# A change to a kernel

A Trainium2 kernel in Tile for eight cores. Each change is traced through the code before it is run; then its result is given, and at the end why.

## The inputs

From the reference program:

~~~python
D_MODEL = 1024
BATCH = 1
SEQ = 2048
DEPTH = 1
GRID_W = 64
CTX_LEN = 256
D_LRU = 1024
LRU_HEADS = 16
LRU_HEAD_DIM = D_LRU // LRU_HEADS
CONV_WIDTH = 4
CONV_PAD = (2, 1)
LRU_C = 8.0
D_POOL = 512
POOL_WINDOWS = (2, 4, 8, 16)
POOL_GROUP = D_POOL // len(POOL_WINDOWS)
D_FF = 4 * D_MODEL
N_BRANCH = 2
D_IN = 2 * D_LRU + D_POOL + N_BRANCH * D_MODEL
IN_SPLITS = (D_LRU, 2 * D_LRU, 2 * D_LRU + D_POOL)
N_MOD = 6
EPS = 1e-6
kernel_name = "hybrid_rglru_pool_dit_block"
_drawn_inputs = setup_float32
def setup_float32(seed: int = 0) -> dict:
    key = jax.random.key(0)
    ks = jax.random.split(key, 24)
    f32 = jnp.float32
    D, L_ = D_MODEL, DEPTH
    def nrm(k, shape, scale):
        return jax.random.normal(k, shape, f32) * scale
    u = jax.random.uniform(ks[15], (L_, 2, D_LRU), f32, minval=0.9, maxval=0.999)
    return {
        "x": nrm(ks[0], (BATCH, SEQ, D), 1.0),
        "c": nrm(ks[1], (BATCH, D), 1.0),
        "ctx": nrm(ks[2], (BATCH, CTX_LEN, D), 1.0),
        "c_ctx": nrm(ks[3], (D,), 1.0),
        "w_ada": nrm(ks[4], (L_, D, N_MOD * D), 0.5 * D ** -0.5),
        "b_ada": nrm(ks[5], (L_, N_MOD * D), 0.02),
        "norm1_g": 1.0 + nrm(ks[6], (L_, D), 0.05),
        "norm2_g": 1.0 + nrm(ks[7], (L_, D), 0.05),
        "w_in": nrm(ks[8], (L_, D, D_IN), D ** -0.5),
        "conv_w": nrm(ks[9], (L_, CONV_WIDTH, D_LRU), CONV_WIDTH ** -0.5),
        "conv_b": nrm(ks[10], (L_, D_LRU), 0.02),
        "lru_w_r": nrm(ks[11], (L_, 2, LRU_HEADS, LRU_HEAD_DIM, LRU_HEAD_DIM), LRU_HEAD_DIM ** -0.5),
        "lru_b_r": nrm(ks[12], (L_, 2, D_LRU), 0.02),
        "lru_w_i": nrm(ks[13], (L_, 2, LRU_HEADS, LRU_HEAD_DIM, LRU_HEAD_DIM), LRU_HEAD_DIM ** -0.5),
        "lru_b_i": nrm(ks[14], (L_, 2, D_LRU), 0.02),
        "lru_lambda": jnp.log(u) - jnp.log1p(-u),
        "w_lru_out": nrm(ks[16], (L_, D_LRU, D), D_LRU ** -0.5),
        "pool_w": nrm(ks[17], (L_, len(POOL_WINDOWS), POOL_GROUP, POOL_GROUP), POOL_GROUP ** -0.5),
        "pool_scale": 1.0 + nrm(ks[18], (L_, D_POOL), 0.1),
        "w_pool_out": nrm(ks[19], (L_, D_POOL, D), D_POOL ** -0.5),
        "w_o": nrm(ks[20], (L_, D, D), D ** -0.5),
        "mlp_w1": nrm(ks[21], (L_, D, D_FF), D ** -0.5),
        "mlp_w2": nrm(ks[22], (L_, D_FF, D), D_FF ** -0.5),
        "final_g": 1.0 + nrm(ks[23], (D,), 0.05),
    }
def setup_float32(seed=0):
    import zlib
    import numpy as np
    out = dict(_drawn_inputs(seed))
    spreads = {}
    factors = {'ctx': 8.0,
     'c_ctx': 4.294,
     'norm1_g': 3.902,
     'conv_b': 5.538,
     'lru_b_r': 29.634,
     'lru_b_i': 24.97,
     'pool_scale': 3.932,
     'norm2_g': 8.0}
    for name, (base, spread) in spreads.items():
        noise = np.random.default_rng([zlib.crc32(name.encode()), seed]).standard_normal(out[name].shape)
        drawn = base * np.exp(spread * noise) if base else spread * noise
        out[name] = __import__('jax').numpy.asarray(drawn.astype(out[name].dtype))
    for name, factor in factors.items():
        out[name] = (out[name] * factor).astype(out[name].dtype)
    return out
def setup_inputs():
    return {k: jnp.asarray(v).astype(jnp.bfloat16) for k, v in setup_float32(0).items()}
~~~

## The kernel

This version passes the check below.

~~~python
from contextlib import ExitStack
import numpy as np
import concourse.bass as bass
from concourse import mybir
from concourse.libnrt import PhysicalAddress, get_dma_mask_from_physical, logical_to_physical_core_id
from concourse.masks import make_identity
FP = mybir.dt.float32
BF = mybir.dt.bfloat16
AF = mybir.ActivationFunctionType
OP = mybir.AluOpType
ALL = ("core_a", "core_b", "hbm")
GROUPS = [list(range(8))]
P = 128
D = 1024
NK = 8
TOK = 256
CTOK = 32
XT = TOK + CTOK
SEQ = 2048
CTX = 256
NA = CTX + SEQ
WINDOWS = (2, 4, 8, 16)
GRID_W = 64
KB = 1024
def input_shard_spec():
    return {
        "x": (None, ALL, None),
        "ctx": (None, ALL, None),
        "w_ada": (None, None, ALL),
        "b_ada": (None, ALL),
        "conv_w": (None, None, ALL),
        "conv_b": (None, ALL),
        "lru_w_r": (None, None, ALL, None, None),
        "lru_w_i": (None, None, ALL, None, None),
        "lru_b_r": (None, None, ALL),
        "lru_b_i": (None, None, ALL),
        "lru_lambda": (None, None, ALL),
    }
def _pool_tables():
    t = np.arange(GRID_W)
    band = np.zeros((P, 4, P), np.float32)
    inv = np.zeros((P, 4, P), np.float32)
    for g, w in enumerate(WINDOWS):
        lo = np.clip(t - w // 2, 0, GRID_W)
        hi = np.clip(t + w - w // 2, 0, GRID_W)
        for r in range(2):
            for i in range(GRID_W):
                col = r * GRID_W + i
                band[r * GRID_W + lo[i]:r * GRID_W + hi[i], g, col] += 1.0
                band[col, g, col] -= float(hi[i] - lo[i])
                inv[:, g, col] = 1.0 / float(hi[i] - lo[i])
    return band, inv
def kernel(tc, ins, outs):
    nc = tc.nc
    out = outs[0]
    V, S, G, SP = nc.vector, nc.scalar, nc.gpsimd, nc.sync
    def after(inst, *others, cls=mybir.DependencyClass.NoSync):
        for o_ in others:
            if o_ is not None:
                tc.add_manual_dep(inst.ins, o_.ins.name, mybir.DependencyInfo(cls, mybir.DependencyReason.DATA), reason="order")
        return inst
    class T:
        last = None
        @classmethod
        def _next(cls, i):
            after(i, cls.last)
            cls.last = i
            return i
        @classmethod
        def matmul(cls, *a, **k):
            return cls._next(nc.tensor.matmul(*a, **k))
        @classmethod
        def transpose(cls, *a, **k):
            return cls._next(nc.tensor.transpose(*a, **k))
    def behind(inst, *others):
        return after(inst, *others, cls=mybir.DependencyClass.Sync)
    with ExitStack() as es:
        pool = lambda name, bufs=1: es.enter_context(tc.tile_pool(name=name, bufs=bufs))
        const = pool("const")
        wp = pool("wp", 8)
        big = pool("big")
        work = pool("work", 2)
        ps = es.enter_context(tc.tile_pool(name="ps", bufs=2, space=bass.MemoryType.PSUM))
        pt = es.enter_context(tc.tile_pool(name="pt", bufs=2, space=bass.MemoryType.PSUM))
        OL = 0
        OR = 41 * KB
        OS = 61 * KB
        OP1 = OS + 18 * KB
        def at(shape, dt, name, off):
            return big.tile(shape, dt, name=name, offset=int(off))
        def mm():
            return ps.tile([P, 512], FP, name="mm", tag="mm")
        def md():
            return ps.tile([P, 1024], FP, name="md", tag="md")
        def tmp():
            return work.tile([P, 1152], FP, name="tl", tag="tl", bufs=3)
        blk = const.tile([P, 2, 2, P], BF, name="blk")
        ident = const.tile([P, P], BF, name="ident")
        make_identity(nc, ident[:])
        G.memset(blk[:], 0.0)
        mhalf = const.tile([P, 1], FP, name="mhalf")
        V.memset(mhalf[:], -0.5)
        last = [None]
        def load(dst, src, *gates):
            i = after(behind(SP.dma_start(out=dst, in_=src), *gates), last[0])
            last[0] = i
            return i
        c_sb = const.tile([P, 2, 8], BF, name="c_sb")
        x_sb = const.tile([P, 2, D], BF, name="x_sb")
        cx_sb = work.tile([CTOK, D], BF, name="cx_sb", tag="xh")
        b_ada = const.tile([P, 6], BF, name="b_ada")
        g1 = const.tile([P, 8], BF, name="g1")
        ada_w = at([P, 8, 768], BF, "ada_w", OR)
        adav = ins["w_ada"][0].rearrange("(p j) n -> p j n", p=P)
        S.dma_start(out=c_sb[:, 0, :], in_=ins["c"][0, :].rearrange("(p j) -> p j", p=P))
        S.dma_start(out=c_sb[:, 1, :], in_=ins["c_ctx"][:].rearrange("(p j) -> p j", p=P))
        S.dma_start(out=cx_sb[:], in_=ins["ctx"][0])
        for t in range(2):
            load(x_sb[:, t, :], ins["x"][0, t * P:(t + 1) * P, :])
        for q in range(2):
            load(ada_w[:, 4 * q:4 * q + 4], adav[:, 4 * q:4 * q + 4])
        load(b_ada[:], ins["b_ada"][0].rearrange("(g p) -> p g", p=P))
        load(g1[:], ins["norm1_g"][0].rearrange("(k p) -> p k", p=P))
        def wchunk(src, name, *gates):
            t = wp.tile([P, 4096], BF, name=name, tag="w")
            dst = t[:].rearrange("p (k n) -> p k n", k=src.shape[1])
            load(dst, src, *gates)
            return dst
        def wcols(v, lo, name, *gates):
            return wchunk(v[:, :, lo:lo + 512], name, *gates)
        def rows(v):
            return ins[v][0].rearrange("(k p) n -> p k n", p=P)
        win = rows("w_in")
        w_u = [wp.tile([P, 4096], BF, name="w_u0", tag="w")[:].rearrange("p (k n) -> p k n", k=8)]
        load(w_u[0][:, :, 0:256], win[:, :, 0:256])
        thc = const.tile([P, 2, 8], FP, name="thc")
        S.activation(thc[:], c_sb[:], AF.Tanh, scale=0.5)
        sil = const.tile([P, 2, 8], FP, name="sil")
        V.scalar_tensor_tensor(sil[:], thc[:], 1.0, c_sb[:], OP.add, OP.mult)
        silb = const.tile([P, 8, 2], BF, name="silb")
        V.tensor_scalar(silb[:].rearrange("p j s -> p s j"), sil[:], 0.5, None, OP.mult)
        def rstd_of(ss, n, name):
            ms = const.tile([n, 1], FP, name=name + "_ms")
            i = V.tensor_scalar(ms[:], ss, 1.0 / D, 1e-6, OP.mult, OP.add)
            r = const.tile([n, 1], FP, name=name + "_r")
            G.tensor_tensor(r[:], ms[:], mhalf[:n, :], OP.pow)
            return r, i
        xT = at([P, NK, XT], BF, "xT", OS)
        prev = [None]
        def normed(i, src, n):
            sq = work.tile([P, D], BF, name="sq", tag="sq", bufs=1)
            ss = const.tile([n, 1], FP, name=f"ss{i}")
            S.activation(sq[:n, :], src, AF.Square, accum_out=ss[:])
            r, ms_i = rstd_of(ss[:], n, f"n1_{i}")
            after(ms_i, prev[0])
            xh = work.tile([P, D], BF, name="xh", tag="xh")
            prev[0] = V.tensor_scalar(xh[:n, :], src, r[:], None, OP.mult)
            tp = pt.tile([P, NK, P], BF, name="tp", tag="tp")
            for k in range(NK):
                t_i = T.transpose(tp[:, k, :n], xh[:n, k * P:(k + 1) * P], ident[:n, :n])
            dst = xT[:, :, i * P:i * P + n]
            if i == 1:
                S.activation(dst, tp[:, :, :n], AF.Copy)
            else:
                V.tensor_copy(dst, tp[:, :, :n])
            return t_i
        ada_mine = const.tile([P, 6, 2], FP, name="ada_mine")
        pa = md()
        def ada_mms(q, prev_i):
            for g in range(6):
                for j in range(4):
                    i = T.matmul(pa[:, 512 * q + 2 * g:512 * q + 2 * g + 2], lhsT=ada_w[:, 4 * q + j, g * P:(g + 1) * P], rhs=silb[:, 4 * q + j, :],
                                 start=j == 0, stop=j == 3)
            return i
        t0 = normed(0, x_sb[:, 0, :], P)
        a0 = ada_mms(0, t0)
        t1 = normed(1, x_sb[:, 1, :], P)
        a1 = ada_mms(1, t1)
        t2 = normed(2, cx_sb[:], CTOK)
        ada_half = const.tile([P, 6, 2], FP, name="ada_half")
        half_done = V.tensor_tensor(ada_half[:], pa[:, 0:12].rearrange("p (g s) -> p g s", s=2), b_ada[:].unsqueeze(2).broadcast_to([P, 6, 2]), OP.add)
        ada_done = V.tensor_tensor(ada_mine[:], pa[:, 512:524].rearrange("p (g s) -> p g s", s=2), ada_half[:], OP.add)
        ada = const.tile([P, 6, NK, 2], FP, name="ada")
        ada_r = ada[:].rearrange("p m k s -> p (m k s)").rearrange("p (r f) -> p r f", r=8)
        with tc.collective(replica_groups=GROUPS, shared_outs=[ada_r], sems=1) as cc:
            (recv,) = cc.sems
            inc = cc.remote_dma_broadcast_einops(ada_r, ada_mine[:].rearrange("p g s -> p (g s)"), remote_sem=recv, repeat="R p f -> S p R f")
            ada_got = cc.wait_inc(recv, inc, acquire=[ada_r])
        load(w_u[0][:, :, 256:512], win[:, :, 256:512], half_done)
        w_u.append(wcols(win, 512, "w_u1"))
        w_p = wcols(win, 2048, "w_p")
        w_g = [wcols(win, 1024, "w_g0")]
        g2 = const.tile([P, 8], BF, name="g2")
        convw = const.tile([P, 4], BF, name="convw")
        convb = const.tile([P, 1], BF, name="convb")
        br = const.tile([P, 2, 2], BF, name="br")
        lam = const.tile([P, 2], BF, name="lam")
        psc = const.tile([P, 4], BF, name="psc")
        band = const.tile([P, 4, P], BF, name="band")
        inv = const.tile([P, 4, P], FP, name="inv")
        poolw = const.tile([P, 4, P], BF, name="poolw")
        fg = const.tile([P, D], BF, name="fg")
        load(convw[:], ins["conv_w"][0].rearrange("k p -> p k"))
        load(convb[:], ins["conv_b"].rearrange("o p -> p o"))
        load(br[:, 0, :], ins["lru_b_r"][0].rearrange("d p -> p d"))
        load(br[:, 1, :], ins["lru_b_i"][0].rearrange("d p -> p d"))
        load(lam[:], ins["lru_lambda"][0].rearrange("d p -> p d"))
        for gi, nm in enumerate(("lru_w_r", "lru_w_i")):
            for h in range(2):
                load(blk[64 * h:64 * h + 64, gi, :, 64 * h:64 * h + 64], ins[nm][0, :, h].rearrange("d i o -> i d o"))
        load(psc[:], ins["pool_scale"][0].rearrange("(k p) -> p k", p=P))
        load(g2[:], ins["norm2_g"][0].rearrange("(k p) -> p k", p=P))
        def scaled(m, gain, name):
            t = const.tile([P, NK, 2], FP, name=name)
            i = V.scalar_tensor_tensor(t[:], ada[:, m], 1.0, gain[:].unsqueeze(2).broadcast_to([P, NK, 2]), OP.add, OP.mult)
            return t, i
        sh1 = ada[:, 0]
        A1, _ = scaled(1, g1, "A1")
        hT = at([P, NK, XT], BF, "hT", OS + 4.5 * KB)
        for k in range(NK):
            for s_, sl in ((0, slice(0, TOK)), (1, slice(TOK, XT))):
                if k % 3 == 1:
                    S.activation(hT[:, k, sl], xT[:, k, sl], AF.Identity, bias=sh1[:, k, s_:s_ + 1], scale=A1[:, k, s_:s_ + 1])
                else:
                    V.tensor_scalar(hT[:, k, sl], xT[:, k, sl], A1[:, k, s_:s_ + 1], sh1[:, k, s_:s_ + 1], OP.mult, OP.add)
        up = at([P, SEQ + 3], BF, "up", OL + 36.5 * KB + 64)
        uc_p = at([P, CTX + 3], BF, "uc_p", OL + 32 * KB)
        for t_, n in ((up, SEQ), (uc_p, CTX)):
            V.memset(t_[:, 0:2], 0.0)
            V.memset(t_[:, n + 2:n + 3], 0.0)
        us = at([P, 8, XT], BF, "us", OS + 9 * KB)
        for n in range(0, 8, 2):
            p_ = md()[:].rearrange("p (h t) -> p h t", h=2)
            for h in range(2):
                m = n + h
                for k in range(NK):
                    T.matmul(p_[:, h, :XT], lhsT=w_u[m // 4][:, k, (m % 4) * P:(m % 4 + 1) * P], rhs=hT[:, k, :], start=k == 0, stop=k == 7)
            us_done = V.tensor_copy(us[:, n, :], p_[:, 0, :XT])
            S.activation(us[:, n + 1, :], p_[:, 1, :XT], AF.Copy)
        up_r = up[:, 2:2 + SEQ].rearrange("p (r t) -> p r t", r=8)
        uc_r = uc_p[:, 2:2 + CTX].rearrange("p (r t) -> p r t", r=8)
        with tc.collective(replica_groups=GROUPS, shared_outs=[up_r, uc_r], sems=2) as cc:
            s1, s2 = cc.sems
            i2 = cc.remote_dma_broadcast_einops(uc_r, us[:, :, TOK:XT], remote_sem=s2, rearrange="R p S f -> S p R f")
            i1 = cc.remote_dma_broadcast_einops(up_r, us[:, :, 0:TOK], remote_sem=s1, rearrange="R p S f -> S p R f")
            cc.wait_inc(s2, i2, acquire=[uc_r])
            u_got = cc.wait_inc(s1, i1, acquire=[up_r])
        band_np, inv_np = _pool_tables()
        band_t = nc.inline_tensor(band_np)
        inv_t = nc.inline_tensor(inv_np)
        after(G.dma_start(out=band[:], in_=band_t[:]), u_got)
        w_g.append(wcols(win, 1536, "w_g1", u_got))
        load(inv[:], inv_t[:])
        load(poolw[:], ins["pool_w"][0].rearrange("g c e -> c g e"))
        w_gt = [wcols(win, 2560 + 512 * i, f"w_gt{i}") for i in range(4)]
        w_po = wchunk(rows("w_pool_out"), "w_po")
        w_o = [wcols(rows("w_o"), 512 * i, f"w_o{i}") for i in range(2)]
        w_lo = [wcols(rows("w_lru_out"), 512 * i, f"w_lo{i}") for i in range(2)]
        load(fg[:], ins["final_g"][:].rearrange("(o d) -> o d", o=1).broadcast_to([P, D]))
        ada_d = nc.dram_tensor("ada_d", [2, D], FP)
        gate = []
        gcol = const.tile([P, 2, NK], FP, name="gcol")
        for i, m in enumerate((2, 5)):
            after(V.tensor_scalar(gcol[:, i], ada[:, m, :, 0], (0.5, 1.0)[i], None, OP.mult), us_done)
            after(G.dma_start(out=ada_d[i].rearrange("(k p) -> p k", p=P), in_=gcol[:, i]), u_got)
        for i, m in enumerate((2, 5)):
            gt_ = const.tile([P, D], FP, name=f"gate{m}")
            G.dma_start(out=gt_[:], in_=ada_d[i:i + 1, :].broadcast_to([P, D]))
            gate.append(gt_)
        diag = const.tile([P, 4, P], BF, name="diag")
        cwf = const.tile([P, 4], FP, name="cwf")
        after(V.tensor_copy(cwf[:], convw[:]), us_done)
        for k in range(4):
            V.tensor_scalar(diag[:, k, :], ident[:], cwf[:, k:k + 1], None, OP.mult)
        cb = const.tile([P, 1], FP, name="cb")
        after(V.tensor_copy(cb[:], convb[:]), us_done)
        hb = const.tile([P, 2, 2], FP, name="hb")
        after(V.tensor_scalar(hb[:], br[:], 0.5, None, OP.mult), us_done)
        lamf = const.tile([P, 2], FP, name="lamf")
        after(V.tensor_scalar(lamf[:], lam[:], -1.0, None, OP.mult), us_done)
        el = const.tile([P, 2], FP, name="el")
        V.scalar_tensor_tensor(el[:], lamf[:], -1.0, lamf[:], OP.mult, OP.min)
        S.activation(el[:], el[:], AF.Exp)
        S.activation(el[:], el[:], AF.Ln, bias=1.0)
        sp = const.tile([P, 2], FP, name="sp")
        V.scalar_tensor_tensor(sp[:], lamf[:], 0.0, el[:], OP.max, OP.add)
        sp4 = const.tile([P, 2, 2], FP, name="sp4")
        V.tensor_scalar(sp4[:, :, 0], sp[:], -4.0, None, OP.mult)
        V.tensor_scalar(sp4[:, :, 1], sp[:], -8.0, None, OP.mult)
        pscf = const.tile([P, 4], FP, name="pscf")
        after(V.tensor_copy(pscf[:], psc[:]), us_done)
        A2, a2_i = scaled(4, g2, "A2")
        after(a2_i, us_done)
        sh2 = ada[:, 3]
        pn = at([P, 2, 512], BF, "pn", OP1)
        def p_proj(t):
            p_ = mm()
            for k in range(NK):
                T.matmul(p_[:, :512], lhsT=hT[:, k, t * P:(t + 1) * P], rhs=w_p[:, k, :], start=k == 0, stop=k == 7)
            V.tensor_copy(pn[:, t, :], p_[:, :512])
        p_proj(0)
        ucv = at([P, NA], BF, "ucv", OL + 27 * KB)
        a_t = [at([P, NA], FP, f"a{d}", OL + 9 * KB * d) for d in range(2)]
        iu = [at([P, NA], BF, f"iu{d}", OL + (18 + 4.5 * d) * KB) for d in range(2)]
        chunks = [(uc_p, 0, 0, CTX), (up, 0, CTX, 1024), (up, 1024, CTX + 1024, 1024)]
        def conv(src, s0, d0, n):
            for c in range(0, n, 512):
                w = min(512, n - c)
                p_ = mm()
                for k in range(4):
                    T.matmul(p_[:, :w], lhsT=diag[:, k, :], rhs=src[:, s0 + c + k:s0 + c + k + w], start=k == 0, stop=k == 3)
                V.tensor_scalar(ucv[:, d0 + c:d0 + c + w], p_[:, :w], cb[:], None, OP.add)
        def gates(src, s0, d0, n):
            for d in range(2):
                for g in range(2):
                    p_ = md()
                    for c in range(0, n, 512):
                        w = min(512, n - c)
                        T.matmul(p_[:, c:c + w], lhsT=blk[:, g, d, :], rhs=ucv[:, d0 + c:d0 + c + w], start=True, stop=True)
                    if g == 0:
                        S.activation(a_t[d][:, d0:d0 + n], p_[:, :n], AF.Tanh, bias=hb[:, 0, d:d + 1], scale=0.5)
                    else:
                        ti = tmp()
                        S.activation(ti[:, :n], p_[:, :n], AF.Tanh, bias=hb[:, 1, d:d + 1], scale=0.5)
                        V.scalar_tensor_tensor(iu[d][:, d0:d0 + n], ti[:, :n], 1.0, ucv[:, d0:d0 + n], OP.add, OP.mult)
        conv(*chunks[0])
        conv(*chunks[1])
        gates(*chunks[0])
        gates(*chunks[1])
        conv(*chunks[2])
        gates(*chunks[2])
        def proj(w, n):
            p_ = md()[:].rearrange("p (h t) -> p h t", h=4)
            for h in range(4):
                for k in range(NK):
                    T.matmul(p_[:, h, :], lhsT=w[n // 4][:, k, h * P:(h + 1) * P], rhs=hT[:, k, 0:TOK], start=k == 0, stop=k == 7)
            return p_
        gg = at([P, NK, TOK], BF, "gg", OS + 13.5 * KB)
        for n in (0, 4):
            V.tensor_copy(gg[:, n:n + 4, :], proj(w_g, n))
        p_proj(1)
        hs = iu
        om = [at([P, NA], BF, f"om{d}", OL + (32 + 4.5 * d) * KB) for d in range(2)]
        HF = NA // 2
        halves = [slice(0, HF), slice(HF, NA)]
        for sl in halves:
            a2 = tmp()
            S.activation(a2[:], a_t[0][:, sl], AF.Exp, bias=sp4[:, 0, 1:2], scale=sp4[:, 0, 1:2])
            V.tensor_scalar(om[0][:, sl], a2[:], 1.0, 0.0, OP.subtract, OP.min)
        for d in range(2):
            last_exp = S.activation(a_t[d][:], a_t[d][:], AF.Exp, bias=sp4[:, d, 0:1], scale=sp4[:, d, 0:1])
        for sl in halves:
            a2 = tmp()
            V.tensor_tensor(a2[:], a_t[1][:, sl], a_t[1][:, sl], OP.mult)
            V.tensor_scalar(om[1][:, sl], a2[:], 1.0, 0.0, OP.subtract, OP.min)
        for d in range(2):
            last_sqrt = after(S.activation(om[d][:], om[d][:], AF.Sqrt, scale=-0.25), last_exp)
            V.tensor_tensor(iu[d][:], om[d][:], iu[d][:], OP.mult)
            if d == 0:
                V.tensor_tensor_scan(hs[0][:], a_t[0][:], iu[0][:], 0.0, OP.mult, OP.add)
            else:
                V.tensor_tensor_scan(hs[1][:, 0:CTX][:, ::-1], a_t[1][:, 0:CTX][:, ::-1], iu[1][:, 0:CTX][:, ::-1], 0.0, OP.mult, OP.add)
                V.tensor_tensor_scan(hs[1][:, CTX:NA][:, ::-1], a_t[1][:, CTX:NA][:, ::-1], iu[1][:, CTX:NA][:, ::-1],
                                     hs[1][:, 0:1], OP.mult, OP.add)
        yo = at([P, 8, TOK], BF, "yo", OL + 32.5 * KB + 32)
        yof = yo[:].rearrange("p s t -> p (s t)")
        V.tensor_tensor(yof, hs[0][:, CTX:], hs[1][:, CTX:], OP.add)
        yT = at([P, 8, TOK], BF, "yT", OS)
        with tc.collective(replica_groups=GROUPS, shared_outs=[yT[:]], sems=1) as cc:
            (recv,) = cc.sems
            inc = cc.remote_dma_broadcast_einops(yT[:], yo[:], remote_sem=recv, rearrange="R p S f -> S p R f")
            y_got = cc.wait_inc(recv, inc, acquire=[yT[:]])
        for hf in range(2):
            for k in range(NK):
                i = G.tensor_tensor(w_o[hf][:, k, :], w_o[hf][:, k, :], gate[0][:, hf * 512:hf * 512 + 512], OP.mult)
                if hf:
                    after(i, y_got)
        mT = at([P, 4, TOK], BF, "mT", OP1 + 2 * KB)
        for t in range(2):
            p_ = mm()[:].rearrange("p (g n) -> p g n", g=4)
            for gi in range(4):
                T.matmul(p_[:, gi, :], lhsT=pn[:, t, gi * P:(gi + 1) * P], rhs=band[:, gi, :], start=True, stop=True)
            V.tensor_tensor(mT[:, :, t * P:(t + 1) * P], p_, inv[:], OP.mult)
        pm = at([P, 4, TOK], BF, "pm", OP1 + 4 * KB)
        for g0 in (0, 2):
            p_ = mm()[:].rearrange("p (g n) -> p g n", g=2)
            for gi in range(2):
                T.matmul(p_[:, gi, :], lhsT=poolw[:, g0 + gi, :], rhs=mT[:, g0 + gi, :], start=True, stop=True)
            V.tensor_tensor(pm[:, g0:g0 + 2], p_, pscf[:, g0:g0 + 2].unsqueeze(2).broadcast_to([P, 2, TOK]), OP.mult)
        thg = at([P, NK, TOK], FP, "thg", OR + 12 * KB)
        mp = at([P, NK, TOK], FP, "mp", OR)
        for n in (0, 4):
            S.activation(thg[:, n:n + 4, :], proj(w_gt, n), AF.Tanh, scale=0.5)
        after(S.activation(gg[:], gg[:], AF.Gelu_apprx_tanh), last_sqrt)
        for n in (0, 4):
            tl = tmp()[:, :1024].rearrange("p (h t) -> p h t", h=4)
            S.activation(tl, proj(w_gt, 8 + n), AF.Tanh, scale=0.5)
            for h0 in (0, 2):
                p_ = mm()[:].rearrange("p (h t) -> p h t", h=2)
                for h in range(2):
                    for k in range(4):
                        T.matmul(p_[:, h, :], lhsT=w_po[:, k, (n + h0 + h) * P:(n + h0 + h + 1) * P], rhs=pm[:, k, :], start=k == 0, stop=k == 3)
                V.scalar_tensor_tensor(mp[:, n + h0:n + h0 + 2, :], tl[:, h0:h0 + 2], 1.0, p_, OP.add, OP.mult)
        for k in range(4):
            V.tensor_tensor(yT[:, 2 * k:2 * k + 2], yT[:, 2 * k:2 * k + 2], gg[:, 2 * k:2 * k + 2], OP.mult)
        mg = at([P, NK, TOK], BF, "mg", OS + 9 * KB)
        for n in range(0, NK, 2):
            p_ = mm()[:].rearrange("p (h t) -> p h t", h=2)
            for h in range(2):
                m = n + h
                for k in range(NK):
                    T.matmul(p_[:, h, :], lhsT=w_lo[m // 4][:, k, (m % 4) * P:(m % 4 + 1) * P], rhs=yT[:, k, :], start=k == 0, stop=k == 7)
            tl = tmp()[:, :512].rearrange("p (h t) -> p h t", h=2)
            V.scalar_tensor_tensor(tl, thg[:, n:n + 2, :], 1.0, p_, OP.add, OP.mult)
            V.tensor_tensor(mg[:, n:n + 2, :], tl, mp[:, n:n + 2, :], OP.add)
        x1 = at([P, 2, D], FP, "x1", OP1)
        h2T = at([P, NK, TOK], BF, "h2T", OS + 4.5 * KB)
        r2, pw = [], []
        for t in range(2):
            ss = const.tile([P, 2], FP, name=f"ss2{t}")
            sq = work.tile([P, D], BF, name="sq", tag="sq", bufs=1)
            p_ = md()
            for hf in range(2):
                sl = slice(hf * 512, hf * 512 + 512)
                for k in range(NK):
                    T.matmul(p_[:, sl], lhsT=mg[:, k, t * P:(t + 1) * P], rhs=w_o[hf][:, k, :], start=k == 0, stop=False)
                T.matmul(p_[:, sl], lhsT=ident[:], rhs=x_sb[:, t, sl], start=False, stop=True)
                S.activation(sq[:, sl], p_[:, sl], AF.Square, accum_out=ss[:, hf:hf + 1])
            s1_ = const.tile([P, 1], FP, name=f"ss2s{t}")
            V.tensor_tensor(s1_[:], ss[:, 0:1], ss[:, 1:2], OP.add)
            r2.append(rstd_of(s1_[:], P, f"n2_{t}")[0])
            pw.append(p_)
        def h2(t):
            xh = work.tile([P, D], BF, name="xh", tag="xh")
            tp = pt.tile([P, NK, P], BF, name="tp", tag="tp")
            V.tensor_scalar(xh[:, 0:512], pw[t][:, 0:512], r2[t][:], None, OP.mult)
            S.activation(xh[:, 512:D], pw[t][:, 512:D], AF.Identity, scale=r2[t][:])
            for k in range(NK):
                T.transpose(tp[:, k, :], xh[:, k * P:(k + 1) * P], ident[:])
            for k in range(NK):
                if k % 2:
                    i = S.activation(h2T[:, k, t * P:(t + 1) * P], tp[:, k, :], AF.Identity, bias=sh2[:, k, 0:1], scale=A2[:, k, 0:1])
                else:
                    i = V.tensor_scalar(h2T[:, k, t * P:(t + 1) * P], tp[:, k, :], A2[:, k, 0:1], sh2[:, k, 0:1], OP.mult, OP.add)
            return i
        hid = at([P, 32, TOK], BF, "hid", OR)
        w1v, w2v = rows("mlp_w1"), rows("mlp_w2")
        def mlp1(w, i, t0, n):
            p_ = (md() if n == TOK else mm())[:, :4 * n].rearrange("p (m t) -> p m t", m=4)
            for m in range(4):
                for k in range(NK):
                    T.matmul(p_[:, m, :], lhsT=w[:, k, m * P:(m + 1) * P], rhs=h2T[:, k, t0:t0 + n], start=k == 0, stop=k == 7)
            rl = tmp()[:, :4 * n].rearrange("p (m t) -> p m t", m=4)
            S.activation(rl, p_, AF.Relu)
            V.tensor_tensor(hid[:, 4 * i:4 * i + 4, t0:t0 + n], rl, rl, OP.mult)
        w1 = [wcols(w1v, 512 * i, f"w1_{i}", y_got) for i in range(2)]
        h2(0)
        for i in range(2):
            mlp1(w1[i], i, 0, P)
        h2_done = h2(1)
        for t in range(2):
            after(V.tensor_copy(x1[:, t, :], pw[t][:]), h2_done)
        for i in range(2):
            mlp1(w1[i], i, P, P)
        for i in range(2, 8):
            mlp1(wcols(w1v, 512 * i, f"w1_{i}"), i, 0, TOK)
        w2 = [wchunk(w2v[:, 4 * i:4 * i + 4, :], f"w2_{i}") for i in range(8)]
        ot = at([P, 2, D], BF, "ot", OS)
        ov = out[0].rearrange("(r t p) d -> t p r d", r=8, t=2)
        oall = [at([P, 8, D], BF, f"oall{t}", OL + 16 * KB * t) for t in range(2)]
        for t in range(2):
            after(G.memset(oall[t][:, 0, 0:2], 0.0), y_got)
        with tc.collective(replica_groups=GROUPS, shared_outs=[oall[0][:], oall[1][:]], sems=8) as cc:
            for t in range(2):
                ss = const.tile([P, 3], FP, name=f"ss3{t}")
                sq = work.tile([P, D], BF, name="sq", tag="sq", bufs=1)
                xf = tmp()
                pieces = ((0, 512), (512, 512)) if t == 0 else ((0, 512), (512, 384), (896, 128))
                for i, (c0, n) in enumerate(pieces):
                    sl = slice(c0, c0 + n)
                    p_ = mm()[:, :n]
                    for k in range(32):
                        T.matmul(p_, lhsT=hid[:, k, t * P:(t + 1) * P], rhs=w2[k // 4][:, k % 4, sl], start=k == 0, stop=k == 31)
                    V.tensor_tensor(xf[:, sl], p_, gate[1][:, sl], OP.mult)
                    V.tensor_tensor(x1[:, t, sl], xf[:, sl], x1[:, t, sl], OP.add)
                    S.activation(sq[:, sl], x1[:, t, sl], AF.Square, accum_out=ss[:, i:i + 1])
                    V.tensor_tensor(xf[:, sl], x1[:, t, sl], fg[:, sl], OP.mult)
                sb = const.tile([P, 1], FP, name=f"sb{t}")
                if t == 0:
                    V.tensor_scalar(sb[:], ss[:, 0:1], D * 1e-6, None, OP.add)
                else:
                    V.scalar_tensor_tensor(sb[:], ss[:, 0:1], D * 1e-6, ss[:, 1:2], OP.add, OP.add)
                ms = const.tile([P, 1], FP, name=f"n3_ms{t}")
                V.tensor_scalar(ms[:], ss[:, len(pieces) - 1:len(pieces)], sb[:], 1.0 / D, OP.add, OP.mult)
                r = const.tile([P, 1], FP, name=f"n3_r{t}")
                G.tensor_tensor(r[:], ms[:], mhalf[:], OP.pow)
                V.tensor_scalar(ot[:, t, :640], xf[:, :640], r[:], None, OP.mult)
                S.activation(ot[:, t, 640:], xf[:, 640:D], AF.Identity, scale=r[:])
                for arm in tc.SwitchCoreId([mybir.EngineType.Pool, mybir.EngineType.SP, mybir.EngineType.Activation], n=128):
                    me = arm.logical % 8
                    base = arm.logical - me
                    if me:
                        root = PhysicalAddress.from_phys(logical_to_physical_core_id(base), node_id=0)
                        cc.remote_dma(oall[t][:, me], ot[:, t, :], remote_sem=cc.sems[me if t else 0], pid=root.pnc, routing_id=root.rid,
                                      dma_engine_mask=get_dma_mask_from_physical(arm.pa.phys, root.phys))
                    else:
                        cc.wait_entry_barrier(synchronizes=[oall[t][:]])
                        SP.dma_start(out=ov[t][:, 0], in_=ot[:, t, :])
                        lanes = {r_: get_dma_mask_from_physical(logical_to_physical_core_id(base + r_), arm.pa.phys).bit_count() for r_ in range(1, 8)}
                        if t == 0:
                            cc.wait_inc(cc.sems[0], sum(lanes.values()), acquire=[oall[t][:]])
                            SP.dma_start(out=ov[t][:, 1:], in_=oall[t][:, 1:])
                        else:
                            for i, r_ in enumerate(sorted(lanes, key=lambda q: (-lanes[q], q))):
                                cc.wait_inc(cc.sems[r_], lanes[r_], acquire=[oall[t][:, r_]])
                                (SP, S)[i % 2].dma_start(out=ov[t][:, r_], in_=oall[t][:, r_])
~~~

## The check

Each version is built for the chip and then run in the instruction-level simulator with its race detector on. The run must end, and the outputs must be finite and agree with the reference within bounds. A version can fail by a data race, a semaphore race, a deadlock, NaN or inf, wrong values, a read of memory that it has not written, or a refusal by the build. The simulator fills memory that was never written with NaN and refuses most reads of bytes that still belong to an earlier tile. Tile gives a tile its slot at its first write; tiles of one tag take their slots in the order in which the code first writes them, while other ready work may be reordered; a deadlock over slots is found when the kernel is built.

## Change 1, to the kernel above

~~~diff
--- before.py
+++ after.py
@@ -293,42 +293,66 @@
         after(a2_i, us_done)
         sh2 = ada[:, 3]
         pn = at([P, 2, 512], BF, "pn", OP1)
-        def p_proj(t):
-            p_ = mm()
-            for k in range(NK):
-                T.matmul(p_[:, :512], lhsT=hT[:, k, t * P:(t + 1) * P], rhs=w_p[:, k, :], start=k == 0, stop=k == 7)
-            V.tensor_copy(pn[:, t, :], p_[:, :512])
+        def p_proj(t, ks=(0, 8), p_=None):
+            p_ = p_ or mm()
+            for k in range(*ks):
+                T.matmul(p_[:], lhsT=hT[:, k, t * P:(t + 1) * P], rhs=w_p[:, k, :], start=k == 0, stop=k == 7)
+            if ks[1] == 8:
+                V.tensor_copy(pn[:, t, :], p_[:])
+            return p_
         p_proj(0)
         ucv = at([P, NA], BF, "ucv", OL + 27 * KB)
         a_t = [at([P, NA], FP, f"a{d}", OL + 9 * KB * d) for d in range(2)]
         iu = [at([P, NA], BF, f"iu{d}", OL + (18 + 4.5 * d) * KB) for d in range(2)]
-        chunks = [(uc_p, 0, 0, CTX), (up, 0, CTX, 1024), (up, 1024, CTX + 1024, 1024)]
-        def conv(src, s0, d0, n):
+        def conv(src, s0, d0, w):
+            p_ = mm()
+            for k in range(4):
+                T.matmul(p_[:, :w], lhsT=diag[:, k, :], rhs=src[:, s0 + k:s0 + k + w], start=k == 0, stop=k == 3)
+            V.tensor_scalar(ucv[:, d0:d0 + w], p_[:, :w], cb[:], None, OP.add)
+        def gate_mm(d0, n, d, g):
+            p_ = md()
             for c in range(0, n, 512):
                 w = min(512, n - c)
-                p_ = mm()
-                for k in range(4):
-                    T.matmul(p_[:, :w], lhsT=diag[:, k, :], rhs=src[:, s0 + c + k:s0 + c + k + w], start=k == 0, stop=k == 3)
-                V.tensor_scalar(ucv[:, d0 + c:d0 + c + w], p_[:, :w], cb[:], None, OP.add)
-        def gates(src, s0, d0, n):
-            for d in range(2):
-                for g in range(2):
-                    p_ = md()
-                    for c in range(0, n, 512):
-                        w = min(512, n - c)
-                        T.matmul(p_[:, c:c + w], lhsT=blk[:, g, d, :], rhs=ucv[:, d0 + c:d0 + c + w], start=True, stop=True)
-                    if g == 0:
-                        S.activation(a_t[d][:, d0:d0 + n], p_[:, :n], AF.Tanh, bias=hb[:, 0, d:d + 1], scale=0.5)
-                    else:
-                        ti = tmp()
-                        S.activation(ti[:, :n], p_[:, :n], AF.Tanh, bias=hb[:, 1, d:d + 1], scale=0.5)
-                        V.scalar_tensor_tensor(iu[d][:, d0:d0 + n], ti[:, :n], 1.0, ucv[:, d0:d0 + n], OP.add, OP.mult)
-        conv(*chunks[0])
-        conv(*chunks[1])
-        gates(*chunks[0])
-        gates(*chunks[1])
-        conv(*chunks[2])
-        gates(*chunks[2])
+                T.matmul(p_[:, c:c + w], lhsT=blk[:, g, d, :], rhs=ucv[:, d0 + c:d0 + c + w], start=True, stop=True)
+            if g == 0:
+                S.activation(a_t[d][:, d0:d0 + n], p_[:, :n], AF.Tanh, bias=hb[:, 0, d:d + 1], scale=0.5)
+            else:
+                ti = tmp()
+                S.activation(ti[:, :n], p_[:, :n], AF.Tanh, bias=hb[:, 1, d:d + 1], scale=0.5)
+                V.scalar_tensor_tensor(iu[d][:, d0:d0 + n], ti[:, :n], 1.0, ucv[:, d0:d0 + n], OP.add, OP.mult)
+        mT = at([P, 4, TOK], BF, "mT", OP1 + 2 * KB)
+        pm = at([P, 4, TOK], BF, "pm", OP1 + 4 * KB)
+        def pool_mean(t):
+            p_ = mm()[:].rearrange("p (g n) -> p g n", g=4)
+            for gi in range(4):
+                T.matmul(p_[:, gi, :], lhsT=pn[:, t, gi * P:(gi + 1) * P], rhs=band[:, gi, :], start=True, stop=True)
+            G.tensor_tensor(mT[:, :, t * P:(t + 1) * P], p_, inv[:], OP.mult)
+        def pool_mix(g0):
+            p_ = mm()[:].rearrange("p (g n) -> p g n", g=2)
+            for gi in range(2):
+                T.matmul(p_[:, gi, :], lhsT=poolw[:, g0 + gi, :], rhs=mT[:, g0 + gi, :], start=True, stop=True)
+            G.tensor_tensor(pm[:, g0:g0 + 2], p_, pscf[:, g0:g0 + 2].unsqueeze(2).broadcast_to([P, 2, TOK]), OP.mult)
+        conv(uc_p, 0, 0, CTX)
+        conv(up, 0, CTX, 512)
+        conv(up, 512, CTX + 512, 512)
+        order = [(0, 0), (0, 1), (1, 0), (1, 1)]
+        for d, g in order:
+            gate_mm(0, CTX, d, g)
+        L0, L1 = CTX, CTX + 1024
+        gate_mm(L0, 1024, 0, 0)
+        gate_mm(L0, 1024, 0, 1)
+        conv(up, 1024, L1, 512)
+        gate_mm(L0, 1024, 1, 0)
+        conv(up, 1536, L1 + 512, 512)
+        gate_mm(L0, 1024, 1, 1)
+        p_half = p_proj(1, (0, 4))
+        gate_mm(L1, 1024, 0, 0)
+        p_proj(1, (4, 8), p_half)
+        gate_mm(L1, 1024, 0, 1)
+        pool_mean(0)
+        gate_mm(L1, 1024, 1, 0)
+        pool_mean(1)
+        gate_mm(L1, 1024, 1, 1)
         def proj(w, n):
             p_ = md()[:].rearrange("p (h t) -> p h t", h=4)
             for h in range(4):
@@ -338,7 +362,8 @@
         gg = at([P, NK, TOK], BF, "gg", OS + 13.5 * KB)
         for n in (0, 4):
             V.tensor_copy(gg[:, n:n + 4, :], proj(w_g, n))
-        p_proj(1)
+        pool_mix(0)
+        pool_mix(2)
         hs = iu
         om = [at([P, NA], BF, f"om{d}", OL + (32 + 4.5 * d) * KB) for d in range(2)]
         HF = NA // 2
@@ -375,18 +400,6 @@
                 i = G.tensor_tensor(w_o[hf][:, k, :], w_o[hf][:, k, :], gate[0][:, hf * 512:hf * 512 + 512], OP.mult)
                 if hf:
                     after(i, y_got)
-        mT = at([P, 4, TOK], BF, "mT", OP1 + 2 * KB)
-        for t in range(2):
-            p_ = mm()[:].rearrange("p (g n) -> p g n", g=4)
-            for gi in range(4):
-                T.matmul(p_[:, gi, :], lhsT=pn[:, t, gi * P:(gi + 1) * P], rhs=band[:, gi, :], start=True, stop=True)
-            V.tensor_tensor(mT[:, :, t * P:(t + 1) * P], p_, inv[:], OP.mult)
-        pm = at([P, 4, TOK], BF, "pm", OP1 + 4 * KB)
-        for g0 in (0, 2):
-            p_ = mm()[:].rearrange("p (g n) -> p g n", g=2)
-            for gi in range(2):
-                T.matmul(p_[:, gi, :], lhsT=poolw[:, g0 + gi, :], rhs=mT[:, g0 + gi, :], start=True, stop=True)
-            V.tensor_tensor(pm[:, g0:g0 + 2], p_, pscf[:, g0:g0 + 2].unsqueeze(2).broadcast_to([P, 2, TOK]), OP.mult)
         thg = at([P, NK, TOK], FP, "thg", OR + 12 * KB)
         mp = at([P, NK, TOK], FP, "mp", OR)
         for n in (0, 4):
@@ -415,26 +428,22 @@
             V.tensor_tensor(mg[:, n:n + 2, :], tl, mp[:, n:n + 2, :], OP.add)
         x1 = at([P, 2, D], FP, "x1", OP1)
         h2T = at([P, NK, TOK], BF, "h2T", OS + 4.5 * KB)
-        r2, pw = [], []
-        for t in range(2):
-            ss = const.tile([P, 2], FP, name=f"ss2{t}")
-            sq = work.tile([P, D], BF, name="sq", tag="sq", bufs=1)
-            p_ = md()
-            for hf in range(2):
-                sl = slice(hf * 512, hf * 512 + 512)
-                for k in range(NK):
-                    T.matmul(p_[:, sl], lhsT=mg[:, k, t * P:(t + 1) * P], rhs=w_o[hf][:, k, :], start=k == 0, stop=False)
-                T.matmul(p_[:, sl], lhsT=ident[:], rhs=x_sb[:, t, sl], start=False, stop=True)
-                S.activation(sq[:, sl], p_[:, sl], AF.Square, accum_out=ss[:, hf:hf + 1])
+        def wo_half(t, hf, p_, sq, ss):
+            sl = slice(hf * 512, hf * 512 + 512)
+            for k in range(NK):
+                T.matmul(p_[:, sl], lhsT=mg[:, k, t * P:(t + 1) * P], rhs=w_o[hf][:, k, :], start=k == 0, stop=False)
+            T.matmul(p_[:, sl], lhsT=ident[:], rhs=x_sb[:, t, sl], start=False, stop=True)
+            S.activation(sq[:, sl], p_[:, sl], AF.Square, accum_out=ss[:, hf:hf + 1])
+        def normed2(t, p_, ss):
             s1_ = const.tile([P, 1], FP, name=f"ss2s{t}")
             V.tensor_tensor(s1_[:], ss[:, 0:1], ss[:, 1:2], OP.add)
-            r2.append(rstd_of(s1_[:], P, f"n2_{t}")[0])
-            pw.append(p_)
-        def h2(t):
+            r, _ = rstd_of(s1_[:], P, f"n2_{t}")
             xh = work.tile([P, D], BF, name="xh", tag="xh")
+            V.tensor_scalar(xh[:, 0:512], p_[:, 0:512], r[:], None, OP.mult)
+            S.activation(xh[:, 512:D], p_[:, 512:D], AF.Identity, scale=r[:])
+            return xh
+        def h2(t, xh):
             tp = pt.tile([P, NK, P], BF, name="tp", tag="tp")
-            V.tensor_scalar(xh[:, 0:512], pw[t][:, 0:512], r2[t][:], None, OP.mult)
-            S.activation(xh[:, 512:D], pw[t][:, 512:D], AF.Identity, scale=r2[t][:])
             for k in range(NK):
                 T.transpose(tp[:, k, :], xh[:, k * P:(k + 1) * P], ident[:])
             for k in range(NK):
@@ -443,6 +452,16 @@
                 else:
                     i = V.tensor_scalar(h2T[:, k, t * P:(t + 1) * P], tp[:, k, :], A2[:, k, 0:1], sh2[:, k, 0:1], OP.mult, OP.add)
             return i
+        pw = [md(), md()]
+        ss2 = [const.tile([P, 2], FP, name=f"ss2{t}") for t in range(2)]
+        sq2 = [work.tile([P, D], BF, name="sq", tag="sq", bufs=1) for t in range(2)]
+        wo_half(0, 0, pw[0], sq2[0], ss2[0])
+        wo_half(0, 1, pw[0], sq2[0], ss2[0])
+        xh0 = normed2(0, pw[0], ss2[0])
+        wo_half(1, 0, pw[1], sq2[1], ss2[1])
+        h2(0, xh0)
+        wo_half(1, 1, pw[1], sq2[1], ss2[1])
+        xh1 = normed2(1, pw[1], ss2[1])
         hid = at([P, 32, TOK], BF, "hid", OR)
         w1v, w2v = rows("mlp_w1"), rows("mlp_w2")
         def mlp1(w, i, t0, n):
@@ -454,10 +473,9 @@
             S.activation(rl, p_, AF.Relu)
             V.tensor_tensor(hid[:, 4 * i:4 * i + 4, t0:t0 + n], rl, rl, OP.mult)
         w1 = [wcols(w1v, 512 * i, f"w1_{i}", y_got) for i in range(2)]
-        h2(0)
-        for i in range(2):
-            mlp1(w1[i], i, 0, P)
-        h2_done = h2(1)
+        mlp1(w1[0], 0, 0, P)
+        h2_done = h2(1, xh1)
+        mlp1(w1[1], 1, 0, P)
         for t in range(2):
             after(V.tensor_copy(x1[:, t, :], pw[t][:]), h2_done)
         for i in range(2):
~~~

### Trace

1. The hunks in order.
   - `p_proj(t, ks, p_)`: may split its k loop over two calls and return the `mm` tile; evacuation by `V.tensor_copy` only when `ks[1] == 8`.
   - `conv` now handles one piece of at most 512 columns; `gate_mm` is one (d, g) of the old `gates`.
   - `mT`, `pm` are created earlier; `pool_mean` and `pool_mix` replace the removed pool loops, and their evacuations move from `V.tensor_tensor` to `G.tensor_tensor`.
   - A new order of conv, gate, `p_proj(1)` halves and pool calls.
   - `pool_mix(0)`, `pool_mix(2)` follow the `gg` loop; the old blocks after `yo` go.
   - The `w_o` stage is split into `wo_half`, `normed2`, `h2(t, xh)`; `pw`, `ss2`, `sq2` are created up front.
   - `mlp1(w1[1], 1, 0, P)` moves behind `h2(1, xh1)`.

2. `p_proj` split. `p_half = p_proj(1, (0, 4))` makes matmuls k = 0..3, `start` at k = 0 only, `stop` never. Then `gate_mm(L1, 1024, 0, 0)` writes an `md` tile, in other banks. Then `p_proj(1, (4, 8), p_half)` runs k = 4..7, `stop` at 7. Does another `first_mm` hit the same bank between? The tile `p_half` is one 2 KiB bank; the `md` tile is two others. The bits stay set, so k = 4 adds. `p_ = p_ or mm()` rests on the truth of a tile object; for None it calls `mm()`. With a tile, the printed lines give no `__len__` or `__bool__`; a default object is truthy. Closed as far as the lines show.

3. PSUM slots. `mm` 2 slots of 1 bank, `md` 2 slots of 2 banks, `tp` 2 slots of 8·128·2 = 2048 bytes, 1 bank each: 2 + 4 + 2 = 8 banks, unchanged. During the half open `p_half`, no other `mm` tile is first written before `p_proj(1, (4, 8))`; afterwards `pool_mean(0)` takes the other slot and `pool_mean(1)` waits for the release of `p_half` by its copy. No cycle here.

4. Conv and gate data. `conv(up, 512, CTX + 512, 512)` writes `ucv` columns 768..1279; together with 0..255 and 256..767 that covers L0 = 256 to 1280. The later two cover 1280..1791 and 1792..2303, as L1 + 512 = 1792. `gate_mm(L1, 1024, ...)` comes after both. Reads of `up` end at 1536 + 3 + 512 = 2051 = SEQ + 3. The bounds hold.

5. Who owns the memory of `mT` and `pm` at the earlier point? `pn` lies at OP1 = OS + 18 KiB, 2·512·2 = 2 KiB. `mT` at OP1 + 2 KiB, 4·256·2 = 2 KiB; `pm` at OP1 + 4 KiB, 2 KiB. `ada_w` sits at OR = 41 KiB for 12 KiB, to 53 KiB. `gg` at OS + 13.5 KiB has 4 KiB, to OS + 17.5 KiB. `us` at OS + 9 KiB has 8·288·2 = 4.5 KiB, ending where `gg` starts. Nothing else overlaps `mT` and `pm` before `x1` at OP1 (8 KiB), which comes after `pm`'s last read. Memory closes.

6. Are the other operands of the pool written before? `band` and `inv` are loaded above, `poolw` too, `pscf` by `V.tensor_copy(pscf[:], psc[:])`. `pool_mean(0)` reads `pn[:, 0]`, written by `p_proj(0)`; `pool_mean(1)` reads `pn[:, 1]`, copied in `p_proj(1, (4, 8), p_half)`. `pool_mix` runs after both. Data order holds.

7. Is the engine legal for these evacuations? `p_ = mm()[:]...` is a tile of `ps`, created with `space=bass.MemoryType.PSUM`. The new line is `G.tensor_tensor(mT[:, :, t * P:(t + 1) * P], p_, inv[:], OP.mult)`, with `G` bound to `nc.gpsimd`. Its first input `p_` lies in PSUM. The Trainium skill's PSUM page states that GpSimd has neither a read nor a write port to PSUM, and that a GpSimd op with a PSUM operand fails the back end's BIR verifier. The same goes for `G.tensor_tensor(pm[:, g0:g0 + 2], p_, ...)`. `G` is a named engine, not `nc.any`, so no routing moves the op elsewhere. Every other `G` line, such as `G.tensor_tensor(r[:], ms[:], mhalf[:], OP.pow)` and the `w_o` scaling, has only SBUF operands. Four new instructions break the rule: two from `pool_mean`, two from `pool_mix`.

8. The `w_o` stage. `pw = [md(), md()]` gives tiles first written in order t = 0, t = 1. `sq2` makes two tiles of tag `sq` with `bufs=1`: the second is first written in `wo_half(1, 0, ...)`, after both Square writes of t = 0, so the slot is free by then. `xh` has two buffers: `normed2(0)` and `normed2(1)` write in code order; `h2(0, xh0)` releases the first. `tp` has two slots, with readers behind each. Does anything wait in a circle between `wo_half(1, 1)` and `h2(0)`? The T chain puts the transposes of t = 0 after `wo_half(1, 0)`, and those need `xh0`, which needs only `pw[0]`. No cycle.

9. MLP order. `mlp1(w1[0], 0, 0, P)` and `mlp1(w1[1], 1, 0, P)` read `h2T` columns 0..127, written by `h2(0)`. With n = 128 both use `mm` tiles, while the two `md` slots are held by `pw` until the `x1` copies, which follow `h2_done`. The next `md` users are `mlp1(..., 0, TOK)` for i = 2..7, after those copies. Also `x1` overwrites `pn`, `mT`, `pm`, last read by then. This closes.

10. Weighing. The schedule, slots and values elsewhere hold up. The four GpSimd instructions reading PSUM are certain on every schedule, and they are met while the kernel is being built, ahead of any simulated run. The forecast is a refusal by the build, over an operand that its engine cannot reach.

Verdict before the run: the build refuses it (chance of passing: 3 in 100).

### Result

The version was refused by the build.

~~~text
ValueError: I-567 (InstTensorTensor): ins[0], tensor 'mm_562', is in PSUM, which the Pool engine (nc.gpsimd) cannot read or write, and the compiler refuses it. Issue this instruction on nc.vector or nc.scalar, or give it a tensor in SBUF
~~~

## Trying a fix

Step 7 found this fault. The message's `ins[0]`, tensor `mm_562`, is the `mm()` tile `p_` that a `G.tensor_tensor` of the pool helpers reads from PSUM. Both evacuations, in `pool_mean` and in `pool_mix`, need an engine that reads PSUM; `V` has that access and ran them before the change.

~~~diff
--- before.py
+++ after.py
@@ -327,10 +327,10 @@
             for gi in range(4):
                 T.matmul(p_[:, gi, :], lhsT=pn[:, t, gi * P:(gi + 1) * P], rhs=band[:, gi, :], start=True, stop=True)
-            G.tensor_tensor(mT[:, :, t * P:(t + 1) * P], p_, inv[:], OP.mult)
+            V.tensor_tensor(mT[:, :, t * P:(t + 1) * P], p_, inv[:], OP.mult)
         def pool_mix(g0):
             p_ = mm()[:].rearrange("p (g n) -> p g n", g=2)
             for gi in range(2):
                 T.matmul(p_[:, gi, :], lhsT=poolw[:, g0 + gi, :], rhs=mT[:, g0 + gi, :], start=True, stop=True)
-            G.tensor_tensor(pm[:, g0:g0 + 2], p_, pscf[:, g0:g0 + 2].unsqueeze(2).broadcast_to([P, 2, TOK]), OP.mult)
+            V.tensor_tensor(pm[:, g0:g0 + 2], p_, pscf[:, g0:g0 + 2].unsqueeze(2).broadcast_to([P, 2, TOK]), OP.mult)
         conv(uc_p, 0, 0, CTX)
         conv(up, 0, CTX, 512)
~~~

Both helpers then read their `mm` tile on the Vector engine, with the same operands and the earlier place in the order kept. No tile grows, and PSUM stays at 8 banks. The refusal came before any simulated run, so a second fault could still show: a slot cycle among `mm`, `md` and `tl`, or one around the split `wo_half` stage. The slot orders recounted in the trace show none, so a pass is likely. Chance of passing: 85 in 100.

The patched version passed the check.

The pass confirms that the two `V` lines cure the fault for the check, and that the rest of the change runs with them; the patched version was not run on a chip. No dependency is added. What the patch gives up is the move of these four evacuations from `V` to `G`; the new order of the pool work stays. The forecast for the patch named `tl` among the slots that the trace had recounted. The trace recounts `mm`, `md`, `tp`, `sq` and `xh`, and never `tl`; that no cycle runs through `tl` is shown by the build of the patched version. No further place needs mending.

## Why change 1 failed

The Trainium skill's PSUM page decides the case: GpSimd can neither read nor write PSUM, while VectorE may read it, with at most one tensor input from there. Before the change `V.tensor_tensor` kept to this rule, as the patched lines do again: `p_` is the one PSUM input, and `inv` and `pscf` are in SBUF.

On a chip. The build refuses this version, so no program exists and nothing reaches a chip.

The trace in hindsight. The forecast was right, and step 7 decided it by following `G` to `nc.gpsimd` and `p_` to a PSUM tile; its count of four instructions holds. One side remark there is false: "Every other `G` line" has "only SBUF operands". The two `G.dma_start` lines through `ada_d`, each run twice, have a DRAM operand, and `G.dma_start(out=band[:], in_=band_t[:])` reads an inline tensor; none names a PSUM tile, so the finding stands.

Step 2 rested on an unprinted default, the truth of a tile in `p_ = p_ or mm()`. The patched version keeps that line, the split `p_proj(1)`, the earlier `mT` and `pm`, and the reordered `w_o` stage, and it passed, so those doubts are settled under the check. The run showed no second fault behind the refusal.

To carry over. When a change moves an instruction from `V` to `G`, check the memory space of every operand back to its tile pool. A PSUM tile rules out GpSimd, however sound the order and the slots are.
